# A change to a kernel

A Trainium2 kernel in Tile for eight cores. Each change is traced through the code before it is run; then its result is given, and at the end why.

## The inputs

From the reference program:

~~~python
D_MODEL = 1024
BATCH = 1
SEQ = 512
DEPTH = 2
MIX_WIDTH = D_MODEL
CONV_WIDTH = MIX_WIDTH // 2
CONV_GROUPS = 8
CONV_K = 3
RET_HEADS = 4
RET_WIDTH = MIX_WIDTH - CONV_WIDTH
RET_HEAD_DIM = RET_WIDTH // RET_HEADS
CHUNK = 128
D_FF = 4 * D_MODEL
ROPE_BASE = 10000.0
EPS = 1e-6
N_MOD = 6
IN_SIZES = (CONV_WIDTH, CONV_WIDTH, CONV_WIDTH, RET_WIDTH, RET_WIDTH, RET_WIDTH, RET_WIDTH)
IN_COLS = sum(IN_SIZES)
IN_SPLITS = [int(s) for s in np.cumsum(IN_SIZES)[:-1]]
kernel_name = "hybrid_shortconv_retention_adaln_trunk"
_drawn_inputs = setup_float32
def setup_float32(seed: int = 0) -> dict:
    key = jax.random.key(0)
    ks = jax.random.split(key, 14)
    f32 = jnp.float32
    x = jax.random.normal(ks[0], (BATCH, SEQ, D_MODEL), f32)
    c = jax.random.normal(ks[1], (BATCH, D_MODEL), f32)
    norm1_g = 1.0 + 0.05 * jax.random.normal(ks[2], (DEPTH, D_MODEL), f32)
    w_in = jax.random.normal(ks[3], (DEPTH, D_MODEL, IN_COLS), f32) * D_MODEL ** -0.5
    conv_w = jax.random.normal(ks[4], (DEPTH, CONV_K, CONV_WIDTH), f32) * CONV_K ** -0.5
    ret_norm_g = 1.0 + 0.05 * jax.random.normal(ks[5], (DEPTH, RET_WIDTH), f32)
    w_out = jax.random.normal(ks[6], (DEPTH, MIX_WIDTH, D_MODEL), f32) * MIX_WIDTH ** -0.5
    norm2_g = 1.0 + 0.05 * jax.random.normal(ks[7], (DEPTH, D_MODEL), f32)
    w_up = jax.random.normal(ks[8], (DEPTH, D_MODEL, D_FF), f32) * D_MODEL ** -0.5
    w_down = jax.random.normal(ks[9], (DEPTH, D_FF, D_MODEL), f32) * D_FF ** -0.5
    w_ada = jax.random.normal(ks[10], (DEPTH, D_MODEL, N_MOD * D_MODEL), f32) * (0.5 * D_MODEL ** -0.5)
    b_ada = 0.02 * jax.random.normal(ks[11], (DEPTH, N_MOD * D_MODEL), f32)
    final_g = 1.0 + 0.05 * jax.random.normal(ks[12], (D_MODEL,), f32)
    return {"x": x, "c": c, "norm1_g": norm1_g, "w_in": w_in, "conv_w": conv_w,
            "ret_norm_g": ret_norm_g, "w_out": w_out, "norm2_g": norm2_g,
            "w_up": w_up, "w_down": w_down, "w_ada": w_ada, "b_ada": b_ada,
            "final_g": final_g}
def setup_float32(seed=0):
    import zlib
    import numpy as np
    out = dict(_drawn_inputs(seed))
    spreads = {}
    factors = {'ret_norm_g': 5.365}
    for name, (base, spread) in spreads.items():
        noise = np.random.default_rng([zlib.crc32(name.encode()), seed]).standard_normal(out[name].shape)
        drawn = base * np.exp(spread * noise) if base else spread * noise
        out[name] = __import__('jax').numpy.asarray(drawn.astype(out[name].dtype))
    for name, factor in factors.items():
        out[name] = (out[name] * factor).astype(out[name].dtype)
    return out
def setup_inputs():
    return {k: jnp.asarray(v).astype(jnp.bfloat16) for k, v in setup_float32(0).items()}
~~~

## The kernel

This version passes the check below. Parts that the changes do not touch are left out, as marked.

~~~python
import math
import numpy as np
import concourse.bass as bass
from concourse import mybir
BF = mybir.dt.bfloat16
F32 = mybir.dt.float32
ALU = mybir.AluOpType
ACT = mybir.ActivationFunctionType
P = 128
MM = 0.066
D = 1024
T = 512
NC = 4
EPS = 1e-6
BUFS = {"hs": 4, "y": 4, "r": 3, "sq": 4, "row": 4, "rms": 4, "ln": 3, "rc": 4, "gt": 4, "qk": 4, "G1": 4, "ge": 4, "xb": 4, "t1": 3, "t2": 3, "vr": 3, "vm": 4, "sT": 3, "osq": 3, "otmp": 3, "orstd": 3}
NBUFS = {"in": 2, "pr": 1, "ff": 3, "misc": 2}
BASE = (10.0, 40.0)
STEP = 7.0
MIX = 0.3
PACE = (20.0, 0.7)
CORES = ("core_a", "core_b", "hbm")
def input_shard_spec():
    return {
        "x": (None, None, CORES),
        "norm1_g": (None, CORES),
        "norm2_g": (None, CORES),
        "final_g": (CORES,),
        "ret_norm_g": (None, CORES[1:]),
        "conv_w": (None, None, CORES[1:]),
        "w_out": (None, None, CORES),
        "w_up": (None, None, CORES),
        "w_down": (None, CORES, None),
    }
# ... lines 34 to 59 left out
class Task:
    __slots__ = ("eng", "dur", "fn", "deps", "prio", "alloc", "at", "link", "start", "end", "idx")
    def __init__(self, idx, eng, dur, fn, deps, prio, alloc):
        self.idx, self.eng, self.dur, self.fn, self.deps, self.prio, self.alloc = idx, eng, dur, fn, deps, prio, alloc
        self.start = self.end = None
        self.at = prio
        self.link = None
class Plan:
    SAME = {"PE": 0.0, "DVE": 0.12, "ACT": 0.15, "POOL": 0.05, "SP": 0.0, "DMA": 0.0, "CLOCK": 0.0}
    def __init__(self):
        self.tasks = []
        self.slots = {}
    def slot(self, tag):
        rec = {"tag": tag, "readers": []}
        return rec
    def add(self, eng, dur, fn, deps, prio, alloc=None, reads=()):
        norm = []
        for d in deps:
            if d is None:
                continue
            t, lat = d if isinstance(d, tuple) else (d, None)
            if lat is None:
                lat = self.SAME[eng] if t.eng == eng else (0.22 if t.eng == "ACT" else 0.14)
            norm.append((t, lat))
        t = Task(len(self.tasks), eng, dur, fn, norm, prio, alloc)
        for rec in reads:
            rec["readers"].append(t)
        self.tasks.append(t)
        return t
    def order(self, nbufs):
# ... lines 90 to 93 left out
        for t in self.tasks:
            for dep, lat in t.deps:
                succ.setdefault(dep, []).append((t, lat))
        tail = {}
        wait = {t: len(succ.get(t, [])) for t in self.tasks}
        ends = [t for t in self.tasks if not wait[t]]
        while ends:
            t = ends.pop()
            tail[t] = t.dur + max([lat + tail[n] for n, lat in succ.get(t, [])], default=0.0)
            for dep, lat in t.deps:
                wait[dep] -= 1
                if not wait[dep]:
# ... lines 106 to 113 left out
        def ready(t):
            at = 0.0
            for d, lat in t.deps:
                if d.end is None:
                    return None
# ... lines 119 to 133 left out
        while left:
            best = None
            for e, lst in todo.items():
                pick = None
                for t in lst:
# ... lines 139 to 141 left out
                    if at is None:
                        if e == "SP":
                            break
                        continue
                    st = max(at, now[e])
                    key = (st, at if e == "DMA" else t.prio, t.idx)
                    if pick is None or key < pick[0]:
                        pick = (key, t, st)
                    if e == "SP":
                        break
                if pick is not None and (best is None or pick[2] < best[2]):
                    best = (e, pick[1], pick[2])
            e, t, st = best
            t.start, t.end = st, st + t.dur
            now[e] = t.end if e != "CLOCK" else 0.0
            if t.link is not None:
                sent.append(t)
            if t.alloc is not None:
                users[t.alloc["tag"]].append(t.alloc)
            todo[e].remove(t)
            if not todo[e]:
                del todo[e]
            left -= 1
        return sorted(self.tasks, key=lambda t: (t.start, t.idx))
def kernel(tc, ins, outs):
    nc = tc.nc
    out = outs[0]
    G = [list(range(8))]
    const_np, dec_np = _tables()
    const_d = nc.inline_tensor(const_np, name="tab_const")
    dec_d = nc.inline_tensor(dec_np, name="tab_dec")
    x, w_in = ins["x"], ins["w_in"]
    from contextlib import ExitStack
    es = ExitStack()
    with es:
        res = es.enter_context(tc.sbuf_pool(name="res", bufs=1))
        wk = es.enter_context(tc.sbuf_pool(name="wk", bufs=3))
        pp = es.enter_context(tc.psum_pool(name="pp", bufs=8))
        def R(shape, dt, name, tag=None):
            return res.tile(shape, dt, name=name, tag=tag or name)
        def W(shape, dt, tag):
            return wk.tile(shape, dt, name=tag, tag=tag, bufs=BUFS.get(tag, 2))
        def PS(tag, name):
            return pp.tile([P, 512], F32, name=name, tag=tag, bufs=NBUFS[tag])
        def PSB(tag, name):
            return pp.tile([P, 1024], BF, name=name, tag=tag, bufs=NBUFS[tag])
        nc.scalar.preload_act_table_set("natural_log_exp_and_others")
        pid = nc.sync.partition_id()
        hi = nc.s_assert_within(pid >> 2, 0, 1, skip_runtime_bounds_check_because="a core index below 8 shifted right by 2 is 0 or 1")
        pid_v = nc.vector.partition_id()
        pid_a = nc.scalar.partition_id()
        stat = R([P, 16 * P], BF, "stat")
        nc.vector.memset(stat[:, 512:], 0.0)
        spare = R([P, 8], BF, "spare")
        nc.vector.memset(spare[:, bass.ds(pid_v, 1)], 0.0)
        ones = R([P, P], BF, "ones")
        nc.vector.memset(ones[:], 1.0)
        onesm = R([P, P], BF, "onesm")
        nc.vector.memset(onesm[:], 1.0 / 128.0)
        epst = R([P, 1], F32, "epst")
        nc.vector.memset(epst[:], EPS)
        zrow = R([P, 1280], BF, "zrow")
        nc.gpsimd.memset(zrow[:], 0.0)
        bpad = R([P, 4, P], BF, "bpad")
        nc.vector.memset(bpad[:], 0.0)
        pbuf = [R([P, 2 + T], BF, f"pbuf{l}") for l in range(2)]
        for l in range(2):
            nc.vector.memset(pbuf[l][:, 0:2], 0.0)
        const = R([P, 1280], BF, "const")
        ident = const[:, 0:128]
        rotm = const[:, 128:256]
        cosT = const[:, 256:768]
        sinT = const[:, 768:1280]
        crow = R([8, P], BF, "crow")
        xo = R([P, NC, P], BF, "xo")
        V2 = R([32, P], BF, "V2")
        V3 = R([32, P], BF, "V3")
        dec = R([P, 514], BF, "dec")
        was = R([P, 8, 256], BF, "was", tag="xw")
        mz = R([P, 8, 2], F32, "mz")
        win = [[R([P, 8, P], BF, f"win0_{m}") for m in range(4)], [None] * 4]
        wa1 = R([P, 8, 512], BF, "wa1", tag="wa1")
        wout = [R([P, 8, P], BF, f"wout{l}") for l in range(2)]
        wup = [R([P, 8, 512], BF, "wup0"), None]
        wdn = [R([P, 4, D], BF, "wdn0"), None]
        wa2 = R([P, 8, 768], BF, "wa2", tag="wa2")
        mb = R([P, 8, 4], F32, "mb")
        mc = R([P, 8, 6], F32, "mc")
        yall = [[R([P, 8, P], BF, f"yall{l}_{c}") for c in range(NC)] for l in range(2)]
        h2all = [[R([P, 8, P], BF, f"h2all{l}_{c}") for c in range(NC)] for l in range(2)]
        rs = [[R([P, 8, P], BF, f"rs{l}_{c}") for c in range(NC)] for l in range(2)]
        h1 = [[R([P, 8, P], BF, f"h1_{l}_{c}") for c in range(NC)] for l in range(2)]
        fin = [R([P, 8, P], BF, f"fin{c}") for c in range(NC)]
        ssall = [R([P, 8, 1], F32, f"ssall{c}") for c in range(NC)]
        shared = [mz[:], mb[:], mc[:], stat[:]] + [t[:] for t in ssall]
        for group in (*yall, *h2all, *rs, *h1, fin):
            shared += [t[:] for t in group]
        xres = R([P, NC, P], F32, "xres")
        VT = R([P, 16], F32, "VT")
        own = {}
        st = {}
        plan = Plan()
        free_sems = []
        own_cols = bass.ds(pid * 128, P)
        loads = []
        pace = [0.0, 0.0]
        last_pe = [None]
        insts = []
        gate_info = mybir.DependencyInfo(mybir.DependencyClass.Sync, mybir.DependencyReason.DATA)
        flight = [4]
        def load(dur, fn, deps=(), tiny=False):
            if dur < 0.1 or tiny:
                q = plan.add("SP", 0.4, fn, deps, 0)
                return (plan.add("DMA", dur, None, [(q, 0.7)], 0), 1.0)
            if len(loads) >= flight[0]:
                deps = (*deps, (loads[-flight[0]], 1.0))
                prev = insts[len(loads) - flight[0]]
                inner = fn
                def fn():
                    inst = inner()
                    tc.add_manual_dep(inst.ins, prev[0].ins.name, gate_info, reason="bounds the loads in flight")
                    return inst
            box = [None]
            insts.append(box)
            if pace[1]:
                pace[0] += pace[1]
                gate = plan.add("CLOCK", 0.0, None, [], pace[0])
                deps = (*deps, gate)
                plain = fn
                def fn():
                    inst = plain()
                    if last_pe[0] is not None:
                        tc.add_manual_dep(inst.ins, last_pe[0].ins.name, gate_info, reason="paces the weight loads")
                    return inst
            final = fn
            def fn():
                box[0] = final()
            q = plan.add("SP", 0.46, fn, deps, 0)
            t = plan.add("DMA", dur, None, [(q, 0.7)], 0)
            loads.append(t)
            return (t, 1.0)
        def dma(dst, src):
            return lambda: nc.sync.dma_start(out=dst(), in_=src)
        L = {}
        wa_v = ins["w_ada"][0].rearrange("(k p) (m c) -> p k m c", p=P, m=6)
        def load_a(dur, fn, lag=0.8):
            q = plan.add("ACT", 0.4, fn, [], -200)
            return (plan.add("DMA", dur, None, [(q, lag)], 0), 1.0)
        def dma_a(dst, src):
            return lambda: nc.scalar.dma_start(out=dst(), in_=src)
        L["xo"] = load(0.37, dma(lambda: xo[:], x[0].rearrange("(p n) d -> p n d", n=NC)))
        for q in range(2):
            L["was"] = load_a(0.73, dma_a(lambda q=q: was[:, 4 * q:4 * q + 4, :], ins["w_ada"][0][4 * q * P:(4 * q + 4) * P, bass.ds(pid_a * 256, 256)].rearrange("(k p) c -> p k c", p=P)), 0.95 if q else 1.9)
        L["v0"] = load_a(0.01, dma_a(lambda: V2[2:4, :], ins["b_ada"][0].rearrange("(m c) -> m c", c=P)[bass.ds(pid_a * 2, 2), :]))
        L["const0"] = load(0.18, dma(lambda: const[:, 0:256], const_d[:, 0:256]), tiny=True)
        L["crow"] = load(0.02, dma(lambda: crow[:], ins["c"][0].rearrange("(k p) -> k p", p=P)))
        L["v2"] = load(0.01, dma(lambda: V2[0:2, :], ins["norm1_g"][:, :]))
        offs = [pid * 128 + 512 + hi * 512, pid * 128 + 1024 + hi * 512, pid * 128 + 2048, pid * 128 + hi * 2560]
        def load_win(l, m, n, deps=()):
            s_ = 8 // n
            for q in range(n):
                L["win", l, m] = load(1.46 / n, dma(lambda q=q: win[l][m][:, q * s_:(q + 1) * s_, :], w_in[l][q * s_ * P:(q + 1) * s_ * P, bass.ds(offs[m], P)].rearrange("(k p) c -> p k c", p=P)), deps)
        load_win(0, 0, 2)
        load_win(0, 1, 2)
# ... lines 306 to 317 left out
        def load_wout(l):
            for q in range(2):
                L["wout", l] = load(0.37, dma(lambda q=q: wout[l][:, 4 * q:4 * q + 4, :], ins["w_out"][l].rearrange("(p k) c -> p k c", k=8)[:, 4 * q:4 * q + 4, :]))
        def load_wup(l):
            for k in range(8):
                L["wup", l] = load(0.4, dma(lambda k=k: wup[l][:, k, :], ins["w_up"][l][k * P:(k + 1) * P, :]))
        def load_wdn(l, deps=()):
            for k in range(4):
                for hh in range(2):
                    L["wdn", l] = load(0.4, dma(lambda k=k, hh=hh: wdn[l][:, k, 512 * hh:512 * hh + 512], ins["w_down"][l][k * P:(k + 1) * P, 512 * hh:512 * hh + 512]), deps)
        load_wout(0)
        for k in range(0, 8, 2):
# ... lines 330 to 333 left out
        for k in range(8):
            L["wa2"] = load(0.6, dma(lambda k=k: wa2[:, k, :], ins["w_ada"][1][k * P:(k + 1) * P, bass.ds(pid * 768, 768)]))
        def bcast(dst, src, pat, dur, deps, prio, kind="repeat"):
            def fn():
                sem = free_sems.pop(0)
                d = dst()
                inc = own["cc"].remote_dma_broadcast_einops(d, src(), remote_sem=sem, **{kind: pat}, **({"sizes": {"t": 8}} if " t " in pat else {}))
                own["cc"].wait_inc(sem, inc, acquire=[d])
            b = plan.add("POOL", 0.08, fn, deps, prio)
            t = plan.add("DMA", dur, None, [(b, 0.33)], prio)
            b.link = t
            return (t, 0.25)
        AG = "R p f -> S p R f"
        PE, DVE, ACTE = "PE", "DVE", "ACT"
        add = plan.add
        act = nc.scalar.activation
        vec = nc.vector
        def mm(o, lhsT, rhs, start, stop):
            last_pe[0] = nc.tensor.matmul(o, lhsT, rhs, start=start, stop=stop)
# ... lines 353 to 357 left out
            def f_sq():
                d["sq"] = W([P, P], BF, "sq")
                act(d["sq"][:], src(), ACT.Square)
            t1 = add(ACTE, 0.2, f_sq, dep, prio)
            rec = plan.slot(tag)
            def f_mm():
                d["ps"] = PS(tag, "pst")
                mm(d["ps"][:, 0:P], ones[:], d["sq"][:], True, True)
            t2 = add(PE, MM, f_mm, [t1], prio, alloc=rec)
            def f_row():
                d["row"] = W([1, P], BF, "row")
                act(d["row"][:], d["ps"][0:1, 0:P], ACT.Copy)
# ... lines 370 to 373 left out
        def ln_ms(key, prio, tag="misc"):
# ... lines 375 to 377 left out
            def f_mm():
                d["ps"] = PS(tag, "pss")
                mm(d["ps"][:, 0:P], ones[:], stat[:, i * P:(i + 1) * P], True, True)
            t1 = add(PE, MM, f_mm, [r], prio, alloc=rec)
            def f_ln():
                d["ln"] = W([P, P], F32, "ln")
                act(d["ln"][:], d["ps"][:, 0:P], ACT.Ln, bias=epst[:, 0:1], scale=1.0 / D)
            t2 = add(ACTE, 0.25, f_ln, [t1], prio, reads=[rec])
            return d, t2
        def expo(d, name, dt, scale, dep, prio):
            def fn():
                d[name] = W([P, P], dt, name)
                act(d[name][:], d["ln"][:], ACT.Exp, scale=scale)
            return add(ACTE, 0.2, fn, [dep], prio)
# ... lines 392 to 395 left out
            def f_mm():
                d["ps"] = PS(tag, "pcol")
                mm(d["ps"][:, 0:1], stat[:, i * P:(i + 1) * P], ones[:, 0:1], True, True)
            t1 = add(PE, 0.05, f_mm, [r], prio, alloc=rec)
            def f_a():
                d["rc"] = W([P, 1], F32, "rc")
                act(d["rc"][:], d["ps"][:, 0:1], ACT.Ln, bias=epst[:, 0:1], scale=1.0 / D)
                act(d["rc"][:], d["rc"][:], ACT.Exp, scale=-0.5)
# ... lines 404 to 407 left out
        def f():
            d0["px"] = PSB("misc", "px")
            for c in range(NC):
                nc.tensor.transpose(d0["px"][:, c * P:(c + 1) * P], xo[:, c, :], ident)
        t_px = add(PE, 0.45, f, [L["xo"], L["const0"]], 0, alloc=rx)
        rc_ = plan.slot("misc")
        def f():
            d0["pc"] = PSB("misc", "pc")
            nc.tensor.transpose(d0["pc"][:, 0:8], crow[:], ident[0:8, 0:8])
# ... lines 417 to 419 left out
        def f():
            act(ce[:], d0["pc"][:, 0:8], ACT.Exp, scale=-1.0)
            act(ce[:], ce[:], ACT.Ln, bias=1.0)
            act(ce[:], ce[:], ACT.Exp, scale=-1.0)
# ... lines 424 to 431 left out
        def xview(sl):
            v = d0["px"][:, 0:512].rearrange("p (n q) -> p q n", n=NC)
            return v[:, sl.start // NC:sl.stop // NC, :]
        def q4(ap):
            return ap.rearrange("p (q n) -> p q n", n=NC)
# ... lines 437 to 444 left out
            def f(sl=sl, dd=dd):
                dd["ps"] = PS("ff", "ps0")
                mm(dd["ps"][:, sl], ones[:], sq0[:, sl], True, True)
# ... lines 448 to 453 left out
            def f(sl=sl, dd=dd):
                dd["ps1"] = PS("ff", "ps1")
                mm(dd["ps1"][:, sl], ones[0:8, :], stat[0:8, sl], True, True)
# ... lines 457 to 462 left out
        def f():
            d0["pa"] = PS("misc", "pa")
            for m in range(2):
                for k in range(8):
                    mm(d0["pa"][:, m:m + 1], was[:, k, m * P:(m + 1) * P], cact[:, k:k + 1], k == 0, k == 7)
        t_pa = add(PE, 0.45, f, [t_cact, L["was"]], -3, alloc=ra)
        for n_, after in ((3, t_pa), (6, t_ps1)):
            rw = plan.slot("in")
            def f(n_=n_):
                warm = PS("in", "warm")
                for k in range(n_):
                    mm(warm[:], stat[:, 512:640], stat[:, 512:1024], True, True)
            add(PE, 0.43 * n_, f, [after], 50, alloc=rw)
        rv = plan.slot("in")
        def f():
            d0["pv"] = PSB("in", "pv")
            nc.tensor.transpose(d0["pv"][:, 0:4], V2[0:4, :], ident[0:4, 0:4])
        t_pv = add(PE, 0.1, f, [L["v0"], L["v2"], L["const0"]], -3, alloc=rv)
        vs = R([P, 6], F32, "vs")
        a1 = R([P, 1], F32, "a1_0")
        t_vc = add(DVE, 0.15, lambda: (vec.tensor_copy(vs[:, 4:6], d0["pv"][:, 2:4]), vec.tensor_copy(VT[:, 0:2], d0["pv"][:, 0:2])), [t_pv], -3, reads=[rv])
        t = add(DVE, 0.07, lambda: vec.tensor_tensor(out=vs[:, 0:2], in0=d0["pa"][:, 0:2], in1=vs[:, 4:6], op=ALU.add), [t_pa, t_vc], -3, reads=[ra])
        got = bcast(lambda: mz[:], lambda: vs[:, 0:2], "R p f -> S p R f", 0.02, [t], -3)
        def f():
            vec.tensor_copy(vs[:, 2:4].rearrange("p (m o) -> p m o", o=1), mz[:].rearrange("p r m -> p (r m)").rearrange("p (m j) -> p m j", j=8)[:, :, bass.ds(pid_v, 1)])
            vec.scalar_tensor_tensor(out=a1[:], in0=vs[:, 3:4], scalar=1.0, in1=VT[:, 0:1], op0=ALU.add, op1=ALU.mult)
        t_a1 = add(DVE, 0.25, f, [got, t_vc], -3)
        rv3 = plan.slot("in")
        def f():
            d0["pv3"] = PSB("in", "pv3")
            nc.tensor.transpose(d0["pv3"][:, 0:11], V3[0:11, :], ident[0:11, 0:11])
        t_pv3 = add(PE, 0.1, f, [L["v3"], L["const0"], t_pa], 1, alloc=rv3)
        t_v3 = add(DVE, 0.07, lambda: vec.tensor_copy(VT[:, 2:13], d0["pv3"][:, 0:11]), [t_pv3], 3, reads=[rv3])
        role = R([P, 3], F32, "role")
        taps = R([P, 6, P], BF, "taps")
        def f():
            vec.tensor_copy(role[:, 0:2], dec[:, 512:514])
            vec.tensor_scalar(out=role[:, 2:3], in0=role[:, 0:1], scalar1=-0.5, scalar2=None, op0=ALU.mult)
            vec.tensor_scalar(out=VT[:, 5:7], in0=VT[:, 5:7], scalar1=role[:, 0:1], scalar2=None, op0=ALU.mult)
            vec.tensor_scalar(out=VT[:, 7:13], in0=VT[:, 7:13], scalar1=role[:, 1:2], scalar2=None, op0=ALU.mult)
        t_vt = add(DVE, 0.4, f, [t_a1, t_v3, L["vs"]], 3)
        t_taps = []
        for l in range(2):
            def f(l=l):
                for kk in range(3):
                    vec.tensor_scalar(out=taps[:, 3 * l + kk, :], in0=ident, scalar1=VT[:, 7 + 3 * l + kk:8 + 3 * l + kk], scalar2=None, op0=ALU.mult)
            t_taps.append(add(DVE, 0.45, f, [t_vt], 3 if l == 0 else 30))
        rcv = {}
        for c in range(NC):
            d = {}
            def f(c=c, d=d):
                rr = ln0[:, c * P:(c + 1) * P]
                vec.scalar_tensor_tensor(out=rr, in0=xres[:, c, :], scalar=a1[:], in1=rr, op0=ALU.mult, op1=ALU.mult)
                d["hs"] = W([P, P], BF, "hs")
                vec.tensor_scalar(out=d["hs"][:], in0=rr, scalar1=vs[:, 2:3], scalar2=None, op0=ALU.add)
            t = add(DVE, 0.55, f, [t_r0[min(c, 1)], t_a1, t_xres], c + 2)
            rcv["h1", 0, c] = bcast(lambda c=c: h1[0][c][:], lambda d=d: d["hs"][:], AG, 0.73, [t], c + 2)
        def gemv(dst, wt, nt, boff, name, wdep, prio):
            d = {}
            rec = plan.slot("misc")
            prev = t_cact
            for m in range(nt):
                def f(m=m):
                    if m == 0:
                        d["ps"] = PS("misc", "ps_" + name)
                    ps = d["ps"]
                    for k in range(8):
                        mm(ps[:, m:m + 1], wt[:, k, m * P:(m + 1) * P], cact[:, k:k + 1], k == 0, False)
                    mm(ps[:, m:m + 1], zrow[:, boff + m * P:boff + (m + 1) * P], ones[:, 0:1], False, True)
                prev = add(PE, 0.2, f, [prev, wdep], prio, alloc=rec if m == 0 else None)
            def f():
                d["src"] = R([P, nt], F32, "src_" + name)
                vec.tensor_copy(d["src"][:], d["ps"][:, 0:nt])
            t = add(DVE, 0.07, f, [prev], prio, reads=[rec])
            return bcast(dst, lambda: d["src"][:], AG, 0.06, [t], prio), prev
        def bias_cols(tiles, sh, name, deps, prio):
            d = {}
            shb = R([P, 8], BF, "shb_" + name)
            bc = R([P, 4], F32, "bcol_" + name)
            t = add(DVE, 0.07, lambda: vec.tensor_copy(shb[:], sh()), deps, prio)
            rec = plan.slot("misc")
            for m in range(4):
                def f(m=m):
                    if m == 0:
                        d["ps"] = PS("misc", "psb")
                    for k in range(8):
                        mm(d["ps"][:, m:m + 1], tiles()[m][:, k, :], shb[:, k:k + 1], k == 0, k == 7)
                t = add(PE, 0.18, f, [t], prio, alloc=rec if m == 0 else None)
            t = add(DVE, 0.07, lambda: vec.tensor_copy(bc[:], d["ps"][:, 0:4]), [t], prio, reads=[rec])
            return bc, t
        def bias_row(tiles, sh, name, deps, prio):
            bc, t = bias_cols(tiles, sh, name, deps, prio)
            d = {}
            br = R([P, 4, P], BF, "brow_" + name)
            t = add(DVE, 0.07, lambda: vec.tensor_copy(bpad[:, :, 0:1].rearrange("p m o -> p (m o)"), bc[:]), [t], prio)
            rec2 = plan.slot("misc")
            def f():
                d["pt"] = PSB("misc", "pbt")
                for m in range(4):
                    nc.tensor.transpose(d["pt"][:, m * P:(m + 1) * P], bpad[:, m, :], ident)
            t = add(PE, 0.28, f, [t], prio, alloc=rec2)
            t = add(ACTE, 0.5, lambda: act(br[:].rearrange("p m c -> p (m c)"), d["pt"][:, 0:512], ACT.Copy), [t], prio, reads=[rec2])
            return br, t
        def pick(full, n, name):
            o = R([P, n], F32, name)
            def f():
                vec.tensor_copy(o[:].rearrange("p (m o) -> p m o", o=1), full[:].rearrange("p r m -> p (r m)").rearrange("p (m j) -> p m j", j=8)[:, :, bass.ds(pid_v, 1)])
            return o, f
        def up_tiles(l):
            return [wup[l][:, :, m * P:(m + 1) * P] for m in range(4)]
        def prio_of(l, c, off):
            return BASE[l] + STEP * c + off
# ... lines 575 to 577 left out
        t_ob = add(DVE, 0.1, fpick, [r_mb], 11)
        t_mb = add(DVE, 0.1, lambda: vec.scalar_tensor_tensor(out=a2_0[:], in0=ob[:, 2:3], scalar=1.0, in1=VT[:, 2:3], op0=ALU.add, op1=ALU.mult), [t_ob, t_vt], 11)
        own["g1", 0], own["g2", 0], own["a2", 0] = ob[:, 0:1], ob[:, 3:4], a2_0[:]
        own["bup", 0] = bias_cols(lambda: up_tiles(0), lambda: mb[:].rearrange("p r m -> p (r m)")[:, 8:16], "up0", [r_mb, L["wup", 0]], 15)
        P_C = 22
        r_mc, t_gc = gemv(lambda: mc[:], wa2, 6, 512, "mc", L["wa2"], P_C)
        L_gc = t_gc
        def alloc_win1(m):
            if m < 2:
                if win[1][0] is None:
                    pair = R([P, 2, 8, P], BF, "win1_01", tag="xw")
                    win[1][0], win[1][1] = pair[:, 0], pair[:, 1]
            else:
                win[1][m] = R([P, 8, P], BF, f"win1_{m}")
        def alloc_wdn1():
            wdn[1] = R([P, 4, D], BF, "wdn1", tag="wa1")
        def load_win1(m):
            first = [True]
            for q in range(4):
                def f(q=q):
                    if q == 0:
                        alloc_win1(m)
                    return nc.sync.dma_start(out=win[1][m][:, 2 * q:2 * q + 2, :], in_=w_in[1][2 * q * P:(2 * q + 2) * P, bass.ds(offs[m], P)].rearrange("(k p) c -> p k c", p=P))
                L["win", 1, m] = load(0.37, f, [t_pa])
        for m in (2, 0, 1, 3):
            load_win1(m)
        load_wout(1)
        for k in range(8):
            def f(k=k):
                if k == 0:
                    wup[1] = R([P, 8, 768], BF, "wup1", tag="wa2")[:, :, 0:512]
                return nc.sync.dma_start(out=wup[1][:, k, :], in_=ins["w_up"][1][k * P:(k + 1) * P, :])
            L["wup", 1] = load(0.4, f, [L_gc])
        for k in range(4):
            for hh in range(2):
                def f(k=k, hh=hh):
                    if k == 0 and hh == 0:
                        alloc_wdn1()
                    return nc.sync.dma_start(out=wdn[1][:, k, 512 * hh:512 * hh + 512], in_=ins["w_down"][1][k * P:(k + 1) * P, 512 * hh:512 * hh + 512])
                L["wdn", 1] = load(0.4, f, [t_gb])
        oc, fpick = pick(mc, 6, "own_c")
        ac = R([P, 2], F32, "a_1")
        t_oc = add(DVE, 0.1, fpick, [r_mc], P_C)
        def f():
            vec.scalar_tensor_tensor(out=ac[:, 0:1], in0=oc[:, 1:2], scalar=1.0, in1=VT[:, 1:2], op0=ALU.add, op1=ALU.mult)
            vec.scalar_tensor_tensor(out=ac[:, 1:2], in0=oc[:, 4:5], scalar=1.0, in1=VT[:, 3:4], op0=ALU.add, op1=ALU.mult)
        t_mc = add(DVE, 0.2, f, [t_oc, t_vt], P_C)
        own["g1", 1], own["g2", 1] = oc[:, 2:3], oc[:, 5:6]
        own["a1", 1], own["a2", 1] = ac[:, 0:1], ac[:, 1:2]
        t_mod = [t_mb, t_mc]
        own["bin"] = bias_row(lambda: win[1], lambda: mc[:].rearrange("p r m -> p (r m)")[:, 0:8], "in1", [r_mc, L["win", 1, 2], L["win", 1, 0], L["win", 1, 1], L["win", 1, 3]], P_C + 3)
        own["bup", 1] = bias_cols(lambda: up_tiles(1), lambda: mc[:].rearrange("p r m -> p (r m)")[:, 24:32], "up1", [r_mc, L["wup", 1]], P_C + 12)
        rowt = R([P, 2, P], F32, "rowt")
        dg = R([P, 2, P], BF, "dg")
        def f():
            vec.tensor_scalar(out=dg[:, 0, :], in0=ident, scalar1=own["g2", 1], scalar2=None, op0=ALU.mult)
            vec.tensor_scalar(out=dg[:, 1, :], in0=ident, scalar1=VT[:, 4:5], scalar2=None, op0=ALU.mult)
        t = add(DVE, 0.3, f, [t_mc, t_vt], P_C + 20)
        rr_ = plan.slot("misc")
        def f():
            d0["prow"] = PS("misc", "prow")
            mm(d0["prow"][:, 0:256], ones[:], dg[:].rearrange("p a b -> p (a b)"), True, True)
        t = add(PE, 0.14, f, [t], P_C + 20, alloc=rr_)
        own["rowt"] = add(ACTE, 0.27, lambda: act(rowt[:].rearrange("p a b -> p (a b)"), d0["prow"][:, 0:256], ACT.Copy), [t], P_C + 20, reads=[rr_])
        kr = [[None] * NC for _ in range(2)]
        vv = [[None] * NC for _ in range(2)]
        done = {}
        def IN(l, c):
            p = prio_of(l, c, 0)
            d = {}
            st["in", l, c] = d
            rq, rg = plan.slot("in"), plan.slot("in")
            h = h1[l][c]
            lo = l == 0
            got = rcv["h1", l, c]
            t = None
            for m in range(2):
                def f(m=m):
                    if m == 0:
                        d["pqk"] = PS("in", "pqk")
                    for k in range(8):
                        mm(d["pqk"][:, m * P:(m + 1) * P], win[l][m][:, k, :], h[:, k, :], k == 0 and (lo or m == 0), lo and k == 7)
                t = add(PE, 8 * MM, f, [got, t, L["win", l, m]], p, alloc=rq if m == 0 else None)
            tq = t
            if lo and c == 0:
                t_pv3.deps.append((t, 0.0))
            def f():
                d["pvg"] = PS("in", "pvg")
                for k in range(8):
                    mm(d["pvg"][:, 128:256], win[l][3][:, k, :], h[:, k, :], k == 0, lo and k == 7)
            t = add(PE, 8 * MM, f, [got, L["win", l, 3]], p + 0.1, alloc=rg)
            def f():
                for k in range(8):
                    mm(d["pvg"][:, 0:128], h[:, k, :], win[l][2][:, k, :], k == 0 and lo, lo and k == 7)
            tv = add(PE, 8 * MM, f, [got, t, L["win", l, 2]], p + 0.2)
            if lo:
                def f():
                    d["qk"] = W([P, 2, P], BF, "qk")
                    act(d["qk"][:].rearrange("p a b -> p (a b)"), d["pqk"][:, 0:256], ACT.Copy)
                d["t_qk"] = add(ACTE, 0.27, f, [tq], p + 0.3, reads=[rq])
                def f():
                    d["g"] = W([P, P], BF, "gt")
                    act(d["g"][:], d["pvg"][:, 128:256], ACT.Copy)
                d["t_g"] = add(ACTE, 0.16, f, [t], p + 0.5, reads=[rg])
            else:
                key = ("s1", 1, c)
                dl, tl = ln_ms(key, p)
# ... lines 685 to 688 left out
                def f():
                    for m in range(2):
                        mm(d["pqk"][:, m * P:(m + 1) * P], br[:, m, :], dl["rms"][:], False, m == 1)
                tq = add(PE, 2 * MM, f, [tq, t_rms, t_br], p + 0.15)
                def f():
                    mm(d["pvg"][:, 128:256], br[:, 3, :], dl["rms"][:], False, False)
                    mm(d["pvg"][:, 0:128], dl["rms"][:], br[:, 2, :], False, True)
                tv = add(PE, 2 * MM, f, [tv, t_rms, t_br], p + 0.25)
                def f():
                    d["qk"] = W([P, 2, P], BF, "qk")
                    vec.tensor_tensor(out=d["qk"][:], in0=d["pqk"][:, 0:256].rearrange("p (a b) -> p a b", a=2), in1=dl["r"][:].unsqueeze(1).to_broadcast([P, 2, P]), op=ALU.mult)
                d["t_qk"] = add(DVE, 0.34, f, [tq, t_r], p + 0.3, reads=[rq])
                def f():
                    d["g"] = W([P, P], BF, "gt")
                    vec.tensor_tensor(out=d["g"][:], in0=d["pvg"][:, 128:256], in1=dl["r"][:], op=ALU.mult)
                d["t_g"] = add(DVE, 0.2, f, [tv, t_r], p + 0.5, reads=[rg])
            def f():
                d["vr"] = W([P, P], BF, "vr")
                d["vm"] = W([P, 1], F32, "vm")
                sc = 1.0 if lo else dc["rc"][:, 0:1]
                act(d["vr"][:], d["pvg"][:, 0:128], ACT.Copy, scale=sc, accum_out=d["vm"][:])
            t = add(ACTE, 0.3, f, [tv, None if lo else t_rc], p + 1, reads=[rg])
            def f():
                vv[l][c] = R([P, P], BF, f"v{l}_{c}")
                act(vv[l][c][:], d["vr"][:], ACT.Identity, scale=-128.0, bias=d["vm"][:, 0:1])
            done["v", l, c] = add(ACTE, 0.295, f, [t], p + 1)
        def RA(l, c):
# ... lines 716 to 718 left out
            def f():
                d["t1"] = W([P, 2, P], BF, "t1")
                vec.tensor_tensor(out=d["t1"][:], in0=d["qk"][:], in1=cosT[:, c * P:(c + 1) * P].unsqueeze(1).to_broadcast([P, 2, P]), op=ALU.mult)
            t1 = add(DVE, 0.2, f, [d["t_qk"], L["tab"]], p)
            def f():
                d["t2"] = W([P, 2, P], BF, "t2")
                vec.tensor_tensor(out=d["t2"][:], in0=d["qk"][:], in1=sinT[:, c * P:(c + 1) * P].unsqueeze(1).to_broadcast([P, 2, P]), op=ALU.mult)
            t2 = add(DVE, 0.2, f, [d["t_qk"], L["tab"]], p)
            rr = plan.slot("misc")
            def f():
                d["prot"] = PS("misc", "prot")
                mm(d["prot"][:, 0:256], ident, d["t1"][:].rearrange("p a b -> p (a b)"), True, False)
                mm(d["prot"][:, 0:256], rotm, d["t2"][:].rearrange("p a b -> p (a b)"), False, True)
            t = add(PE, 4 * MM, f, [t1, t2], p, alloc=rr)
            def f():
                kr[l][c] = R([P, 2, P], BF, f"qkr{l}_{c}")
                act(kr[l][c][:].rearrange("p a b -> p (a b)"), d["prot"][:, 0:256], ACT.Copy)
# ... lines 736 to 739 left out
            def f():
                d["psc"] = PS("misc", "psc")
                for j in range(c + 1):
                    mm(d["psc"][:, j * P:(j + 1) * P], kr[l][j][:, 1, :], kr[l][c][:, 0, :], True, True)
            t = add(PE, (c + 1) * MM, f, [done["k", l, j] for j in range(c + 1)], p + 0.3, alloc=rsc)
            def f():
                d["sT"] = W([P, 512], BF, "sT")
                vec.tensor_tensor(out=d["sT"][:, 0:n], in0=d["psc"][:, 0:n], in1=dec[:, 512 - n:512], op=ALU.mult)
            t = add(DVE, 0.07 + 0.133 * (c + 1), f, [t, L["dec"]], p + 0.3, reads=[rsc])
            pb = pbuf[l]
            t_pb = add(DVE, 0.135, lambda: vec.tensor_tensor(out=pb[:, 2 + c * P:2 + (c + 1) * P], in0=d["qk"][:, 0, :], in1=d["qk"][:, 1, :], op=ALU.mult), [d["t_qk"]], p + 0.45)
            done["pb", l, c] = t_pb
            def f():
                d["pr"] = PS("pr", "pr")
                for kk in range(3):
                    mm(d["pr"][:, 256:384], taps[:, 3 * l + kk, :], pb[:, c * P + kk:c * P + kk + P], kk == 0, False)
                for j in range(c + 1):
                    mm(d["pr"][:, 256:384], vv[l][j][:], d["sT"][:, j * P:(j + 1) * P], False, j == c)
            t_o = add(PE, (c + 4) * MM, f, [t, t_pb, t_taps[l], done.get(("pb", l, c - 1))] + [done["v", l, j] for j in range(c + 1)], p + 0.5, alloc=rp)
            def f():
                d["osq"] = W([P, P], BF, "osq")
                act(d["osq"][:], d["pr"][:, 256:384], ACT.Square)
            t = add(ACTE, 0.16, f, [t_o], p + 0.5, reads=[rp])
            t_var = add(PE, MM, lambda: mm(d["pr"][:, 384:512], onesm[:], d["osq"][:], True, True), [t], p + 0.6)
            def f():
                d["rstd"] = W([P, P], F32, "rstd")
                act(d["rstd"][:], d["pr"][:, 384:512], ACT.Ln, bias=epst[:, 0:1])
            t = add(ACTE, 0.25, f, [t_var], p + 0.6, reads=[rp])
            t_rstd = add(ACTE, 0.295, lambda: act(d["rstd"][:], d["rstd"][:], ACT.Exp, scale=role[:, 2:3]), [t, t_vt], p + 0.6)
            def f():
                d["e"] = W([P, P], F32, "ge")
                act(d["e"][:], d["g"][:], ACT.Exp, scale=-1.0)
            t = add(ACTE, 0.2, f, [d["t_g"]], p + 0.4)
            t = add(ACTE, 0.2, lambda: act(d["e"][:], d["e"][:], ACT.Ln, bias=1.0), [t], p + 0.4)
            t = add(ACTE, 0.2, lambda: act(d["e"][:], d["e"][:], ACT.Exp, scale=-1.0), [t], p + 0.4)
            def f():
                d["G1"] = W([P, P], BF, "G1")
                vec.tensor_scalar(out=d["G1"][:], in0=d["e"][:], scalar1=VT[:, 5 + l:6 + l], scalar2=role[:, 1:2], op0=ALU.mult, op1=ALU.add)
            t = add(DVE, 0.2, f, [t, t_vt], p + 0.4)
            t_g1 = add(DVE, 0.135, lambda: vec.tensor_tensor(out=d["G1"][:], in0=d["G1"][:], in1=d["g"][:], op=ALU.mult), [t, d["t_g"]], p + 0.4)
            def f():
                d["tmp"] = W([P, P], BF, "otmp")
                vec.tensor_tensor(out=d["tmp"][:], in0=d["pr"][:, 256:384], in1=d["rstd"][:], op=ALU.mult)
            t = add(DVE, 0.2, f, [t_o, t_rstd], p + 0.6, reads=[rp])
            def f():
                d["y"] = W([P, P], BF, "y")
                vec.tensor_tensor(out=d["y"][:], in0=d["tmp"][:], in1=d["G1"][:], op=ALU.mult)
            t = add(DVE, 0.135, f, [t, t_g1], p + 0.6)
            rcv["y", l, c] = bcast(lambda: yall[l][c][:], lambda: d["y"][:], "R (q t) f -> S (R q) t f", 0.73, [t], p + 0.6)
        def send_x(l, c, key, scale, dst, t, deps, p):
            d = {}
            def f():
                d["hs"] = W([P, P], BF, "hs")
                vec.tensor_scalar(out=d["hs"][:], in0=xres[:, c, :], scalar1=scale, scalar2=None, op0=ALU.mult)
            t2 = add(DVE, 0.2, f, [t, *deps], p)
            r = bcast(dst, lambda: d["hs"][:], AG, 0.73, [t2], p)
            stats((key, l, c), lambda: xres[:, c, :], [t], p)
            return r, t2
        def OUT(l, c):
            p = prio_of(l, c, 3)
            d = {}
            rec = plan.slot("misc")
            def f():
                d["po"] = PS("misc", "pout")
                for k in range(8):
                    mm(d["po"][:, 0:P], wout[l][:, k, :], yall[l][c][:, k, :], k == 0, k == 7)
            t = add(PE, 8 * MM, f, [rcv["y", l, c], L["wout", l]], p, alloc=rec)
            t = add(DVE, 0.26, lambda: vec.scalar_tensor_tensor(out=xres[:, c, :], in0=d["po"][:, 0:P], scalar=own["g1", l], in1=xres[:, c, :], op0=ALU.mult, op1=ALU.add), [t, t_mod[l], done.get(("x", c))], p, reads=[rec])
            done["x", c] = t
            if l == 1:
                def f():
                    d["xb"] = W([P, P], BF, "xb")
                    act(d["xb"][:], xres[:, c, :], ACT.Copy)
                t2 = add(ACTE, 0.2, f, [t], p + 3)
                rx2 = plan.slot("misc")
                def f():
                    d["px"] = PSB("misc", "pxt")
                    nc.tensor.transpose(d["px"][:, 0:P], d["xb"][:], ident)
                t2 = add(PE, MM, f, [t2], p + 3, alloc=rx2)
                def f():
                    st["xt", c] = R([P, P], F32, f"xt{c}")
                    act(st["xt", c][:], d["px"][:, 0:P], ACT.Copy)
                done["xt", c] = add(ACTE, 0.16, f, [t2], p + 3, reads=[rx2])
            rcv["h2", l, c], _ = send_x(l, c, "s2", own["a2", l], lambda: h2all[l][c][:], t, [], p)
        def UP(l, c):
# ... lines 825 to 829 left out
            for m in range(4):
                def f(m=m):
                    if m == 0:
                        d["pu"] = PS("ff", "pu")
                    for k in range(8):
                        mm(d["pu"][:, m * P:(m + 1) * P], wup[l][:, k, m * P:(m + 1) * P], h2all[l][c][:, k, :], k == 0, k == 7)
                t = add(PE, 8 * MM, f, [t, rcv["h2", l, c], L["wup", l]], p, alloc=rec if m == 0 else None)
                d.setdefault("t_m", []).append(t)
            dl, tl = ln_ms(("s2", l, c), p)
# ... lines 839 to 841 left out
            for hh in range(2):
                sl = slice(hh * 256, hh * 256 + 256)
                def f(hh=hh, sl=sl):
                    if hh == 0:
                        d["z"] = W([P, 4, P], BF, "uz")
                    vec.tensor_tensor(out=d["z"][:, 2 * hh:2 * hh + 2, :], in0=d["pu"][:, sl].rearrange("p (a b) -> p a b", a=2), in1=dl["r"][:].unsqueeze(1).to_broadcast([P, 2, P]), op=ALU.mult)
                ta = add(DVE, 0.34, f, [d["t_m"][2 * hh + 1], t_r], p, reads=[rec])
                tb = []
                for m in (2 * hh, 2 * hh + 1):
                    def f(m=m):
                        if m == 0:
                            d["u"] = W([P, 512], BF, "u")
                        vec.tensor_scalar(out=d["u"][:, m * P:(m + 1) * P], in0=d["z"][:, m, :], scalar1=bc[:, m:m + 1], scalar2=0.0, op0=ALU.add, op1=ALU.max)
                    tb.append(add(DVE, 0.165, f, [ta, t_bc], p))
                def f(hh=hh, sl=sl):
                    if hh == 0:
                        d["u2"] = W([P, 512], BF, "u2")
                    act(d["u2"][:, sl], d["u"][:, sl], ACT.Square)
                d["t_u"].append(add(ACTE, 0.3, f, tb, p))
        def DN(l, c):
# ... lines 862 to 864 left out
            for part, ms in enumerate(((0, 1, 2, 3), (4, 5), (6, 7))):
                rec = plan.slot("ff")
                t = None
                for q in range(len(ms) // 2):
                    def f(part=part, q=q, ms=ms):
                        if q == 0:
                            d["pd", part] = PS("ff", "pd")
                        for g in ms[2 * q:2 * q + 2]:
                            o = (g - ms[0]) * P
                            for k in range(4):
                                mm(d["pd", part][:, o:o + P], wdn[l][:, k, g * P:(g + 1) * P], d["u2"][:, k * P:(k + 1) * P], k == 0, k == 3)
                    t = add(PE, 8 * MM, f, [t, *d["t_u"], L["wdn", l]], p, alloc=rec if q == 0 else None)
                def f(part=part, ms=ms):
                    if part == 0:
                        d["part"] = W([P, 8, P], BF, "part")
                    dst = d["part"][:, ms[0]:ms[-1] + 1, :].rearrange("p a b -> p (a b)")
                    src = d["pd", part][:, 0:len(ms) * P]
                    if part == 1:
                        vec.tensor_copy(dst, src)
                    else:
                        act(dst, src, ACT.Copy)
                td.append(add(DVE if part == 1 else ACTE, (0.48, 0.34, 0.27)[part], f, [t], p, reads=[rec]))
            rcv["rs", l, c] = bcast(lambda: rs[l][c][:], lambda: d["part"][:], "R P S F -> S P R F", 0.73, td, p, kind="rearrange")
        def RS(l, c):
            p = prio_of(l, c, 9)
# ... lines 890 to 893 left out
            def f():
                d["s1"] = W([P, 4, P], BF, "s1")
                vec.tensor_tensor(out=d["s1"][:], in0=r[:, 0:4, :], in1=r[:, 4:8, :], op=ALU.add)
            t = add(DVE, 0.34, f, [rcv["rs", l, c]], p)
            def f():
                d["s2"] = W([P, 2, P], F32, "s2")
                vec.tensor_tensor(out=d["s2"][:], in0=d["s1"][:, 0:2, :], in1=d["s1"][:, 2:4, :], op=ALU.add)
            t = add(DVE, 0.34, f, [t], p)
            def f():
                d["s3"] = W([P, P], F32, "s3")
                vec.tensor_tensor(out=d["s3"][:], in0=d["s2"][:, 0, :], in1=d["s2"][:, 1, :], op=ALU.add)
            t = add(DVE, 0.2, f, [t], p)
            t = add(DVE, 0.26, lambda: vec.scalar_tensor_tensor(out=xres[:, c, :], in0=d["s3"][:], scalar=own["g2", l], in1=xres[:, c, :], op0=ALU.mult, op1=ALU.add), [t, t_mod[l]], p)
            done["x", c] = t
            rcv["h1", 1, c], _ = send_x(1, c, "s1", own["a1", 1], lambda: h1[1][c][:], t, [t_mod[1]], p)
        def LAST(c, d, r, p):
            rec = plan.slot("misc")
            n_, got = 8, rcv["rs", 1, c]
            if c < NC - 1:
                def f():
                    d["s1"] = W([P, 4, P], BF, "s1")
                    vec.tensor_tensor(out=d["s1"][:], in0=r[:, 0:4, :], in1=r[:, 4:8, :], op=ALU.add)
                got = add(DVE, 0.34, f, [got], p)
                def f():
                    d["s2"] = W([P, 2, P], F32, "s2")
                    vec.tensor_tensor(out=d["s2"][:], in0=d["s1"][:, 0:2, :], in1=d["s1"][:, 2:4, :], op=ALU.add)
                got = add(DVE, 0.34, f, [got], p)
                def f():
                    d["s3"] = W([P, 1, P], BF, "s3b")
                    vec.tensor_tensor(out=d["s3"][:], in0=d["s2"][:, 0:1, :], in1=d["s2"][:, 1:2, :], op=ALU.add)
                got = add(DVE, 0.2, f, [got], p)
                n_ = 1
            def f():
                d["pz"] = PS("misc", "pz")
                src = r if n_ == 8 else d["s3"]
                for k in range(n_):
                    mm(d["pz"][:, 0:P], src[:, k, :], ident, k == 0, k == n_ - 1)
            t = add(PE, n_ * MM, f, [got], p, alloc=rec)
            def f():
                d["z"] = W([P, P], F32, "z")
                vec.tensor_tensor(out=d["z"][:], in0=d["pz"][:, 0:P], in1=rowt[:, 0, :], op=ALU.mult)
            t = add(DVE, 0.2, f, [t, own["rowt"]], p, reads=[rec])
            t = add(DVE, 0.2, lambda: vec.tensor_tensor(out=d["z"][:], in0=d["z"][:], in1=st["xt", c][:], op=ALU.add), [t, done["xt", c]], p)
            def f():
                d["zs"] = W([P, P], BF, "zs")
                d["ss"] = W([P, 1], F32, "ss")
                act(d["zs"][:], d["z"][:], ACT.Square, accum_out=d["ss"][:])
            ts = add(ACTE, 0.3, f, [t], p)
            def f():
                d["xg"] = W([P, P], BF, "xg")
                vec.tensor_tensor(out=d["xg"][:], in0=d["z"][:], in1=rowt[:, 1, :], op=ALU.mult)
            tg = add(DVE, 0.2, f, [t, own["rowt"]], p)
            gots = bcast(lambda: ssall[c][:], lambda: d["ss"][:], AG, 0.02, [ts], p)
            got = bcast(lambda: fin[c][:], lambda: d["xg"][:], AG, 0.73, [tg, (gots[0].deps[0][0], 0.05) if c == NC - 1 else None], p)
            def f():
                d["rc"] = W([P, 1], F32, "rcf")
                vec.tensor_reduce(out=d["rc"][:], in_=ssall[c][:].rearrange("p r o -> p (r o)"), axis=mybir.AxisListType.X, op=ALU.add)
            t = add(DVE, 0.08, f, [gots], p)
            def f():
                act(d["rc"][:], d["rc"][:], ACT.Ln, bias=epst[:, 0:1], scale=1.0 / D)
                act(d["rc"][:], d["rc"][:], ACT.Exp, scale=-0.5)
            t = add(ACTE, 0.4, f, [t], p)
            ot = fin[c][:].rearrange("p r f -> p (r f)")
            t1 = add(DVE, 0.36, lambda: vec.tensor_scalar(out=ot[:, 0:768], in0=ot[:, 0:768], scalar1=d["rc"][:, 0:1], scalar2=None, op0=ALU.mult), [got, t], p)
            t2 = add(ACTE, 0.4, lambda: act(ot[:, 768:1024], ot[:, 768:1024], ACT.Copy, scale=d["rc"][:, 0:1]), [got, t], p)
            add("SP", 0.46, lambda: nc.sync.dma_start(out=out[0, c * P:(c + 1) * P, :], in_=ot), [t1, t2], p)
        for l in range(2):
            for stage in (IN, RA, OUT, UP, DN, RS):
                for c in range(NC):
                    stage(l, c)
        tasks = plan.order(NBUFS)
        nsem = 3 + 9 * NC + 2 + 4 * NC
        with tc.collective(replica_groups=G, shared_outs=shared, sems=nsem) as cc:
            own["cc"] = cc
            free_sems.extend(cc.sems)
            with tc.manual_schedule():
                for t in tasks:
                    if t.fn is not None:
                        t.fn()
~~~

## The check

Each version is built for the chip and then run in the instruction-level simulator with its race detector on. The run must end, and the outputs must be finite and agree with the reference within bounds. A version can fail by a data race, a semaphore race, a deadlock, NaN or inf, wrong values, a read of memory that it has not written, or a refusal by the build. The simulator fills memory that was never written with NaN and refuses most reads of bytes that still belong to an earlier tile. Tile gives a tile its slot at its first write; tiles of one tag take their slots in the order in which the code first writes them, while other ready work may be reordered; a deadlock over slots is found when the kernel is built.

## Change 1, to the kernel above

~~~diff
--- before.py
+++ after.py
@@ -202,6 +202,8 @@
         nc.vector.memset(epst[:], EPS)
         zrow = R([P, 1280], BF, "zrow")
         nc.gpsimd.memset(zrow[:], 0.0)
+        epsd = R([P, 1], F32, "epsd")
+        nc.vector.memset(epsd[:], D * EPS)
         bpad = R([P, 4, P], BF, "bpad")
         nc.vector.memset(bpad[:], 0.0)
         pbuf = [R([P, 2 + T], BF, f"pbuf{l}") for l in range(2)]
@@ -631,7 +633,7 @@
         dg = R([P, 2, P], BF, "dg")
         def f():
             vec.tensor_scalar(out=dg[:, 0, :], in0=ident, scalar1=own["g2", 1], scalar2=None, op0=ALU.mult)
-            vec.tensor_scalar(out=dg[:, 1, :], in0=ident, scalar1=VT[:, 4:5], scalar2=None, op0=ALU.mult)
+            vec.tensor_scalar(out=dg[:, 1, :], in0=ident, scalar1=VT[:, 4:5], scalar2=math.sqrt(D), op0=ALU.mult, op1=ALU.mult)
         t = add(DVE, 0.3, f, [t_mc, t_vt], P_C + 20)
         rr_ = plan.slot("misc")
         def f():
@@ -944,19 +946,23 @@
                 vec.tensor_tensor(out=d["xg"][:], in0=d["z"][:], in1=rowt[:, 1, :], op=ALU.mult)
             tg = add(DVE, 0.2, f, [t, own["rowt"]], p)
             gots = bcast(lambda: ssall[c][:], lambda: d["ss"][:], AG, 0.02, [ts], p)
-            got = bcast(lambda: fin[c][:], lambda: d["xg"][:], AG, 0.73, [tg, (gots[0].deps[0][0], 0.05) if c == NC - 1 else None], p)
+            got = bcast(lambda: fin[c][:], lambda: d["xg"][:], AG, 0.73, [tg, (gots[0].deps[0][0], 0.05)], p)
             def f():
                 d["rc"] = W([P, 1], F32, "rcf")
                 vec.tensor_reduce(out=d["rc"][:], in_=ssall[c][:].rearrange("p r o -> p (r o)"), axis=mybir.AxisListType.X, op=ALU.add)
             t = add(DVE, 0.08, f, [gots], p)
-            def f():
-                act(d["rc"][:], d["rc"][:], ACT.Ln, bias=epst[:, 0:1], scale=1.0 / D)
-                act(d["rc"][:], d["rc"][:], ACT.Exp, scale=-0.5)
-            t = add(ACTE, 0.4, f, [t], p)
+            if c == NC - 1:
+                t = add("POOL", 0.3, lambda: nc.gpsimd.tensor_scalar(out=d["rc"][:], in0=d["rc"][:], scalar1=D * EPS, scalar2=-0.5, op0=ALU.add, op1=ALU.pow), [t], p)
+            else:
+                def f():
+                    act(d["rc"][:], d["rc"][:], ACT.Ln, bias=epsd[:, 0:1])
+                    act(d["rc"][:], d["rc"][:], ACT.Exp, scale=-0.5)
+                t = add(ACTE, 0.42, f, [t], p)
             ot = fin[c][:].rearrange("p r f -> p (r f)")
             t1 = add(DVE, 0.36, lambda: vec.tensor_scalar(out=ot[:, 0:768], in0=ot[:, 0:768], scalar1=d["rc"][:, 0:1], scalar2=None, op0=ALU.mult), [got, t], p)
             t2 = add(ACTE, 0.4, lambda: act(ot[:, 768:1024], ot[:, 768:1024], ACT.Copy, scale=d["rc"][:, 0:1]), [got, t], p)
-            add("SP", 0.46, lambda: nc.sync.dma_start(out=out[0, c * P:(c + 1) * P, :], in_=ot), [t1, t2], p)
+            t = add("SP", 0.46, lambda: nc.sync.dma_start(out=out[0, c * P:(c + 1) * P, :], in_=ot), [t1, t2], p)
+            add("DMA", 0.76, None, [(t, 0.65)], p)
         for l in range(2):
             for stage in (IN, RA, OUT, UP, DN, RS):
                 for c in range(NC):
~~~

### Trace

1. Hunks in order.
   - Hunk 1: new resident `epsd` [P,1] F32, set by a VectorE memset to `D * EPS` = 1.024e-3.
   - Hunk 2: `dg[:, 1, :]` gains `scalar2=math.sqrt(D)`, `op1=ALU.mult`, a factor of 32.
   - Hunk 3a: the `fin` broadcast depends on the `ssall` broadcast's POOL task for every c, not only c = 3.
   - Hunk 3b: for c = 3, `rc` is finished on GpSimd by add then pow; for c = 0..2, by Ln with bias `epsd` and no scale, then Exp.
   - Hunk 3c: the output store's task is kept in `t`, and a timing-only DMA task hangs off it. No PSUM tag, bank or collective semaphore is added.

2. `epsd`: who writes it before the first read? `nc.vector.memset(epsd[:], D * EPS)` runs at the kernel's head, under the same name. Its readers are the three ACT Ln instructions in `LAST`. `epsd` is a `[P, 1]` F32 per-partition bias, the form that `epst[:, 0:1]` has elsewhere. Tile tracks the write from VectorE to the read on ScalarE, so the memset precedes the Ln. `res` has bufs=1 and the tag `epsd` is new, so no slot is shared. `epst` stays in use in `ln_ms` and RA and is not orphaned.

3. Space: 4 bytes per partition before padding. The total cannot be formed, since some resident tiles are allocated in lines left out. The growth is tiny and gives no finding.

4. Algebra: does the factor cancel exactly once in each chunk? Before, `rc = (ss/D + EPS)^-0.5`, and the output was z·g·rc. Now `rc = (ss + D·EPS)^-0.5`, which is the old one divided by sqrt(1024) = 32.
   - `rowt[:, 1, :]` is made from `dg[:, 1, :]` through `mm(d0["prow"][:, 0:256], ones[:], dg...)`. The diagonal holds 32·g, and the column sum copies 32·g to all partitions.
   - `xg` = z·32g, so xg·rc = z·g·old rc. This holds for c = 0..2 (Ln/Exp) and for c = 3 (pow).

5. Does the factor leak anywhere else? `rowt[:, 0, :]` comes from `dg[:, 0, :]`, which is unchanged, and it scales `z`. The sum of squares is taken from `z` before index 1 is applied, so it is not inflated. The only printed reader of `rowt[:, 1, :]` is the `xg` line. 32 is a power of two, so rounding `dg`, `xg` and `fin` to bf16 loses no more than before, and the range is far from bf16's limit. Values agree.

6. `tensor_scalar` operands in hunk 2: `scalar1` is the [P,1] F32 column `VT[:, 4:5]`, and `scalar2` is an immediate. The Trainium skill on VectorE scalar operands says that an immediate is fp32, whatever the other scalar's dtype, so the mix is legal. `VT[:, 4:5]` is written by the copy into `VT[:, 2:13]` in `t_v3`. `t_vt` waits for `t_v3`, and this task waits for `t_vt`.

7. Is the GpSimd instruction legal? `in0` and `out` are both `d["rc"][:]`, [P,1] F32 from the `wk` pool, hence SBUF. The rule that GpSimd cannot touch PSUM is not met. Both scalars are immediates: 1.024e-3 and -0.5. Whether GpSimd's `tensor_scalar` takes `ALU.pow` the Trainium skill does not say. This stays a residual build risk, not a fault that can be shown. In place, each element is read and rewritten at its own address.

8. Ordering around that instruction. VectorE's `tensor_reduce` writes `rc`; GpSimd reads and writes it; VectorE (`t1`) and ScalarE (`t2`) read it. All are tile accesses, so Tile sets the waits. In the plan the POOL task depends on the reduce, and `t1` and `t2` depend on `t`, which is rebound to the POOL task for c = 3 and to the ACT task otherwise. Emission order therefore matches the data order. The next Pool instruction never reads `rc`, so the hazard of one Q7 core reading another's output does not arise.

9. Can the POOL wait block the queue that issues broadcasts? For c = 3 the queue carries `gots(3)`, then `fin(3)`, and the pow depends on the arrival of `gots(3)`. Two orders are conceivable.
   - `fin(3)` before the pow: nothing waits behind it.
   - The pow before `fin(3)`: the pow waits for `ssall3` from all eight cores. Each core sent its part with `gots(3)`, which precedes the pow because the reduce depends on it. The pow completes and `fin(3)` follows.
   Earlier chunks' broadcasts behind the pow would also likely only be late, since `gots(3)` takes no data from `fin` of chunks 0..2; slots are taken next.

10. Slots: do the `wk` tags with two buffers close a cycle? `xg` and `ss` have the default bufs=2. `xg(2)` waits for `fin(0)` to have read `xg(0)`; `ss(2)` waits for `gots(0)`; `xg(3)` and `ss(3)` wait likewise on chunk 1.
    - The new edge adds `fin(c)` after `gots(c)`, and `gots(c)` needs `ts(c)` on ScalarE, fed by the same `z(c)` that feeds `xg(c)`.
    - `ts(0)` needs only `z(0)`, not `xg(2)`. The priorities passed in are 7.0 apart from chunk to chunk, and chunk 0's work likely precedes chunk 2's.
    - `rcf(2)` and `rcf(3)` wait for `t1`/`t2` of chunks 0 and 1, which need `fin` and the reduce of those chunks only.
    No backward edge is seen.

11. The index in hunk 3a: `gots` is `(t, 0.25)` from `bcast`, where `t` is the DMA task with deps `[(b, 0.33)]`. `gots[0].deps[0][0]` is therefore the POOL task `b`, which already exists. The edge runs from a lower idx to a higher one and makes no cycle. Semaphores pop in plan order, one per broadcast. The number of broadcasts is unchanged, so `nsem` still fits, and all cores emit one identical program.

12. The trailing DMA task: `add("DMA", 0.76, None, [(t, 0.65)], p)` has `fn` None, so emission skips it. It changes `tail` for its predecessors, which may move priorities. `order` is partly left out, so the exact sequence cannot be traced; plan dependencies still hold in any sequence it returns. `t` is an SP task, and the DMA engine exists in `SAME`. The store still depends on `t1` and `t2`.

13. Late binding: the POOL lambda captures `d`, local to that chunk's `LAST`, and not `t`. The other lambdas use `c`, `d` and `ot`, all function-local. Each `f` is passed as an object before it is rebound. Nothing is read under a wrong name.

14. NaN: `ss` is a sum of squares, and 1.024e-3 is added before pow or Ln, so the base is positive.

15. Weighing: no certain fault is found. The riskiest new access is GpSimd's in-place update of `rc` for c = 3. It is closed by the dependency `[t]` on the reduce and by the `[got, t]` of its two readers. What remains is whether the build accepts pow on that engine, and the reordered plan. The forecast is a pass.

Verdict before the run: it passes the check (chance of passing: 84 in 100).

### Result

The version was refused by the build.

~~~text
AssertionError: tensor_scalar on nc.gpsimd: op0=add and op1=pow must each be one of bypass, add, subtract, mult, max, min, is_equal, is_gt, is_ge, is_le, is_lt, the Pool engine's TENSOR_SCALAR op set (neuron-cc: NCC_IXCG966 "Instruction engine check failed (Pool)"; a bit-vector op pair is a Vector-engine-only form there, NCC_IBIR766). not_equal and the bit-vector ops run on nc.vector.tensor_scalar; divide, pow, mod and abs_max on neither engine's tensor_scalar
~~~

## Trying a fix

The build refuses the one `nc.gpsimd.tensor_scalar` in the code: its `op0=ALU.add` is in the printed Pool set, its `op1=ALU.pow` is not, and the message adds that pow runs on neither engine's `tensor_scalar`. Hunk 3b brought it in for `c == NC - 1`; step 7 left this point open as a build risk. The repair has to supply (ss + D·EPS)^-0.5 for chunk 3 without pow in a `tensor_scalar`. Moving the line to `vec` would be refused too. The branch for chunks 0 to 2 already gives that value as Exp(-0.5·Ln(ss + `epsd`)), so chunk 3 takes it as well, and the 32 in `dg[:, 1, :]` still cancels. The other printed `tensor_scalar` calls use only mult, add and max.

~~~diff
--- before.py
+++ after.py
@@ -952,11 +952,8 @@
                 vec.tensor_reduce(out=d["rc"][:], in_=ssall[c][:].rearrange("p r o -> p (r o)"), axis=mybir.AxisListType.X, op=ALU.add)
             t = add(DVE, 0.08, f, [gots], p)
-            if c == NC - 1:
-                t = add("POOL", 0.3, lambda: nc.gpsimd.tensor_scalar(out=d["rc"][:], in0=d["rc"][:], scalar1=D * EPS, scalar2=-0.5, op0=ALU.add, op1=ALU.pow), [t], p)
-            else:
-                def f():
-                    act(d["rc"][:], d["rc"][:], ACT.Ln, bias=epsd[:, 0:1])
-                    act(d["rc"][:], d["rc"][:], ACT.Exp, scale=-0.5)
-                t = add(ACTE, 0.42, f, [t], p)
+            def f():
+                act(d["rc"][:], d["rc"][:], ACT.Ln, bias=epsd[:, 0:1])
+                act(d["rc"][:], d["rc"][:], ACT.Exp, scale=-0.5)
+            t = add(ACTE, 0.42, f, [t], p)
             ot = fin[c][:].rearrange("p r f -> p (r f)")
             t1 = add(DVE, 0.36, lambda: vec.tensor_scalar(out=ot[:, 0:768], in0=ot[:, 0:768], scalar1=d["rc"][:, 0:1], scalar2=None, op0=ALU.mult), [got, t], p)
~~~

No pow is left, and all four chunks use the Ln and Exp pair with `epsd`, which is set at the head of the kernel. The factor of 32 cancels in every chunk, and no tile, PSUM slot or collective semaphore is added. The remaining risk is the new plan order from the `fin` edges and the timing-only DMA task, which the refused build may have hidden. Their dependencies form no cycle, so a pass is likely. Chance of passing: 92 in 100.

The patched version passed the check.

The run confirms that the whole patched version builds and passes the check; it was not run on a chip, and no hunk was tested alone. "the one `nc.gpsimd.tensor_scalar` in the code" holds for the printed lines only; beyond them it is a guess. The patch cures the fault for the check. It gives up finishing chunk 3's `rc` on GpSimd, and keeps `epsd`, the factor of 32, the `fin` edges and the store's DMA task.

## Why change 1 failed

The deciding rule comes from the message: the build tests each op of a Pool `tensor_scalar` by itself against that engine's op set, so one op outside it refuses the instruction. The message gives no dtype, shape or memory as a ground for this refusal. Before the change these lines were protected because all four chunks formed the inverse root on ScalarE, as an Ln and an Exp, and no op pair was put to GpSimd.

On a chip. The build refuses this version, so no program exists and nothing reaches a chip.

The trace in hindsight. Step 7 went wrong. It reached the deciding line, checked that `rc` lies in SBUF and that both scalars are immediates, and then left `ALU.pow` as "a residual build risk, not a fault that can be shown". A point that the step had not settled was weighed as near acceptance. The printed code gave a warning: every other reciprocal root that is printed in full, in `LAST`, in the column statistics and in RA's `rstd`, is made on ScalarE with Ln and Exp. No other printed VectorE or GpSimd instruction uses pow, and the only other printed GpSimd compute is a memset. That does not prove the rule, which only the checker's op list does.

Step 15 named the in-place update as the riskiest access and closed its ordering, while the op pair stayed open in a forecast of 84 in 100. Steps 2, 4 and 5, on `epsd` and the factor of 32, hold, and the patched version keeps both. The trace named no second fault, and the run of the patched version showed none.

To carry over. When a change moves arithmetic to GpSimd's `tensor_scalar`, check op0 and op1 each against the Pool op set; `pow` and `divide` run on neither GpSimd's nor VectorE's `tensor_scalar`, so an inverse root there has to be formed another way, as with Ln and Exp on ScalarE.
